# A change to a kernel

A Trainium2 kernel in raw Bass. Each change is traced through the code before it is run; then its result is given, and at the end why.

## The inputs

From the reference program:

~~~python
D_MODEL = 1024
BATCH = 1
SEQ = 512
DEPTH = 1
CONV_CH = D_MODEL // 2
CONV_WIDTH = 31
MLA_HEADS = 8
QK_NOPE = D_MODEL // 16
QK_ROPE = D_MODEL // 32
V_DIM = D_MODEL // 16
Q_LORA = 3 * D_MODEL // 8
KV_LORA = D_MODEL // 4
N_BRANCH = 2
IN_COLS = 2 * CONV_CH + Q_LORA + KV_LORA + QK_ROPE + N_BRANCH * D_MODEL
MEM_LEN = 256
X_HEADS = 4
X_HEAD_DIM = D_MODEL // 8
D_FF = 4 * D_MODEL
Q_BLOCK = 128
ROPE_THETA = 10000.0
EPS = 1e-6
CHUNK = 128
A_WIDTH = D_MODEL
A_GROUPS = 8
A_GROUP_DIM = A_WIDTH // A_GROUPS
N_HEADS = 16
HEAD_DIM = 64
B_WIDTH = N_HEADS * HEAD_DIM
DILATED_PATTERNS = ((128, 1), (512, 4), (2048, 16))
BLOCK = 128
N_BRANCHES = 2
NEG_INF = -1e30
IN_COLS_2 = 3 * A_WIDTH + 4 * B_WIDTH + N_BRANCHES * D_MODEL
_drawn_inputs = setup_inputs
def setup_inputs(seed=0):
    out = dict(first_inputs(seed))
    for name, value in second_inputs(seed + 1).items():
        if name != "x":
            out[name + "_2"] = value
    return out
def setup_inputs(seed=0):
    import zlib
    import numpy as np
    out = dict(_drawn_inputs(seed))
    spreads = {}
    factors = {'norm_mix_g': 6.6,
     'conv_b': 3.83,
     'conv_ln_g': 6.507,
     'conv_ln_b': 7.825,
     'q_norm_g': 8.0,
     'kv_norm_g': 8.0,
     'norm_xattn_g': 8.0,
     'norm_mem_g': 8.0,
     'norm_mlp_g': 8.065,
     'final_norm_g': 2.682,
     'b_s_2': 8.232,
     'g_v_2': 25.124}
    for name, (base, spread) in spreads.items():
        noise = np.random.default_rng([zlib.crc32(name.encode()), seed]).standard_normal(out[name].shape)
        drawn = base * np.exp(spread * noise) if base else spread * noise
        out[name] = __import__('jax').numpy.asarray(drawn.astype(out[name].dtype))
    for name, factor in factors.items():
        out[name] = (out[name] * factor).astype(out[name].dtype)
    return out
~~~

## The kernel

This version passes the check below. Parts that the changes do not touch are left out, as marked.

~~~python
from contextlib import ExitStack
import numpy as np
import concourse.bass as bass
from concourse import mybir
F32 = mybir.dt.float32
F32R = mybir.dt.float32r
I32 = mybir.dt.int32
ALU = mybir.AluOpType
ACT = mybir.ActivationFunctionType
AX_X = mybir.AxisListType.X
P = 128
S = 512
D = 1024
DT = D // P
QT = S // P
MEM = 256
CONV = 512
CT = CONV // P
TAPS = 31
PAD = TAPS - 1
HEADS = 8
NOPE, ROPE, VD = 64, 32, 64
QLORA, KVLORA = 384, 256
XH, XD = 4, 128
FF = 4096
# ... lines 26 to 30 left out
LINEAR_Q_SCALE = -float((NOPE + ROPE) ** -0.5)
CROSS_Q_SCALE = -float(XD ** -0.5)
DILATED_Q_SCALE = -0.125
VECS = [("norm_mix_g", 8), ("conv_b", 4), ("conv_ln_g", 4), ("conv_ln_b", 4), ("q_norm_g", 3), ("kv_norm_g", 2),
        ("norm_xattn_g", 8), ("norm_mem_g", 8), ("norm_mlp_g", 8), ("final_norm_g", 8), ("g_norm_2", 8),
        ("g_v_2", 8), ("g_final_2", 8)]
COL, NVEC = {}, 0
# ... lines 38 to 44 stand in the diff
CHUNK0, JOB0, NCHUNKS, NJOBS = {}, {}, 0, 0
for _name, _c, _j in PHASES:
    CHUNK0[_name], JOB0[_name] = NCHUNKS, NJOBS
    NCHUNKS += _c
    NJOBS += _j
NORMS = [("mix", 0), ("q", 3), ("kv", 2), ("conv", 4), ("mem", 0), ("xattn", 8), ("mlp", 8), ("second", 0),
# ... lines 51 to 63 left out
SPLITS = [("mix", 8, 0), ("q", 3, 1), ("kv", 2, 1), ("xattn", 8, 0), ("mlp", 8, 0), ("raw", 8, 0),
          ("second", 8, 1)]
U0, NORMED0, _t, _m = {}, {}, 0, 0
for _name, _n, _normed in SPLITS:
    U0[_name], NORMED0[_name] = _t, _m
    _t, _m = _t + _n, _m + _n * _normed
COUNTS = {n: (c, j) for n, c, j in PHASES}
# ... lines 71 to 76 stand in the diff
TWO_PI = (6.28125, 0.00193500518798828125, 2 * np.pi - 6.28125 - 0.00193500518798828125)
# ... lines 78 to 84 stand in the diff
    def __add__(self, k):
        return Idx(self.static + k, self.per, self.i)
    def times(self, m, k=0):
        v = self.static * m + k
        return v if self.i is None else v + (self.per * m) * self.i
    def v(self):
        return self.times(1)
    def half(self):
        assert self.per % 2 == 0
        return self.static // 2 if self.i is None else self.static // 2 + (self.per // 2) * self.i
    def slot(self, m):
        assert self.per % m == 0
        return self.static % m
def build(nc, a, out):
    ctx = ExitStack()
    with ctx:
        def sem(name):
            return ctx.enter_context(nc.semaphore(name))
        def sb(name, shape, dt=F32, stack=ctx):
            return stack.enter_context(nc.sbuf_tensor(name, shape, dt))
# ... lines 105 to 107 left out
        sc = [bank("sc0"), bank("sc1"), bank("sc2")]
        tr = [bank("tr0"), bank("tr1")]
        ob = bank("ob")
        uh = sb("uh", [P, DT, S], F32R)
        ul = sb("ul", [P, DT, S], F32R)
        st = ExitStack()
        cqh = sb("cqh", [P, 3, S], F32R, st)
        cql = sb("cql", [P, 3, S], F32R, st)
        ckh = sb("ckh", [P, 2, S], F32R, st)
        ckl = sb("ckl", [P, 2, S], F32R, st)
        conv = sb("conv", [P, CT + 1, S + PAD], stack=st)
# ... lines 119 to 124 left out
        st.enter_context(nc.sbuf_tensor("low_half", [P, 16 * S], F32))
# ... lines 126 to 129 left out
        gates = sb("gates", [P, 16, S], stack=st)
# ... lines 131 to 158 left out
        wh = sb("wh", [P, 4, 1024], F32R)
        wl = sb("wl", [P, 4, 1024], F32R)
# ... lines 161 to 164 left out
        cols = sb("cols", [P, NVEC])
        both = sb("both", [P, DT])
        taps = sb("taps", [P, CT * TAPS])
# ... lines 168 to 175 left out
        qt = sb("qt", [P, S])
        kt = sb("kt", [P, S])
        vtok = sb("vtok", [P, QT, P])
        ta, tb, tc, td, te = (sb(n, [P, S]) for n in ("ta", "tb", "tc", "td", "te"))
# ... lines 180 to 195 left out
        oh = sb("oh", [P, 4, S], F32R, st)
        ol = sb("ol", [P, 4, S], F32R, st)
        pa = sb("pa", [P, 1280], stack=st)
        pb = sb("pb", [P, 384], stack=st)
# ... lines 200 to 217 left out
        acc, z = conv[:, 0:CT, 0:S], conv[:, 1:CT + 1, :]
# ... lines 219 to 225 left out
        TOTAL = {"q": pt[:, 0:S], "kv": vtok[:].rearrange("p q d -> p (q d)")}
# ... lines 227 to 235 left out
        raw_landed = [sem("raw0_landed"), sem("raw1_landed")]
        swapped_landed, gating_landed = sem("swapped_landed"), sem("gating_landed")
        hi_made, lo_made = sem("hi_made"), sem("lo_made")
        chunk_entered = sem("chunk_entered")
        lin_ready = sem("lin_ready")
        lin_freed = [sem("lin0_freed"), sem("lin1_freed")]
# ... lines 242 to 248 left out
        u_made, u_high, u_low = sem("u_made"), sem("u_high"), sem("u_low")
        kr_ready, kr_placed = sem("kr_ready"), sem("kr_placed")
        z_made, tap_done = sem("z_made"), sem("tap_done")
        vtr_ready, vtok_placed = sem("vtr_ready"), sem("vtok_placed")
        bias_made = sem("bias_made")
        second_scores_ready = sem("second_scores_ready")
        probs_scaled, turned_ready = sem("probs_scaled"), sem("turned_ready")
        turned_act, turned_dve = sem("turned_copied_scalar"), sem("turned_copied_vector")
        scores_ready, logits_made, probs_made = sem("scores_ready"), sem("logits_made"), sem("probs_made")
        rden_made, o_high, o_low = sem("rden_made"), sem("o_high"), sem("o_low")
# ... lines 259 to 263 left out
        xs_ready, xmax_made, xp_made, xrden_made, xp_scaled = (
            sem(n) for n in ("xs_ready", "xmax_made", "xp_made", "xrden_made", "xp_scaled"))
        xpt_ready, xpt_act, xpt_dve = sem("xpt_ready"), sem("xpt_copied_scalar"), sem("xpt_copied_vector")
        xo_ready, xo_high, xo_low = sem("xo_ready"), sem("xo_high"), sem("xo_low")
        f_sq, f_high, f_low = sem("f_sq"), sem("f_high"), sem("f_low")
# ... lines 269 to 274 stand in the diff
        mlp_scaled, h_added = sem("mlp_scale_made"), sem("h_added")
        memsq_made, mem_scaled = sem("memsq_made"), sem("mem_rows_scaled")
        sums_cleared, minus_made = sem("sums_cleared"), sem("minus_made")
        hsq_made, hsq_added = sem("hsq_made"), sem("hsq_added")
        xmin_made, mem_high, mem_low = sem("xmin_made"), sem("mem_high"), sem("mem_low")
# ... lines 280 to 297 left out
        def wait(eng, s, v):
            if not isinstance(v, int) or v > 0:
                eng.wait_ge(s, v)
        def now(eng, v):
            return v if isinstance(v, int) else eng.snap(eng.to_reg(v))
        def phase(name, per_c=0, per_j=0, i=None):
            return Idx(CHUNK0[name], per_c, i), Idx(JOB0[name], per_j, i)
        def col(name, k=0):
            return cols[:, COL[name] + k:COL[name] + k + 1]
        def evacuated(eng, j):
            eng.wait_ge(lin_freed[j.slot(2)], (j + 2).half())
# ... lines 309 to 316 left out
        BC_READ.update(conv=(y_norm, CT), mlp=(mlp_scaled, 1), second=(rbc_made, 1),
                       final=(x1_made, DT))
        NTOK = {}
        WIDTH = {"q": QLORA, "kv": KVLORA, "conv": CONV}
        NTILES = dict(NORMS)
        SPLIT_TILES = {n: k for n, k, _ in SPLITS}
        SLOTS = {"mlp": (qt, kt)}
        KEYS = [P * (q + 1) for q in range(QT)]
        LOFF = [0, 128, 384, 768]
# ... lines 326 to 331 stand in the diff
        XN_BANKS = [sc[0], sc[1], sc[2], ob, tr[1], lin[1], tr[0], sc[0]]
        TURNED = ([(tr[0], 0), (tr[1], 0), (ob, 0), (tr[1], 384)], [(sc[0], 0), (sc[1], 0), (sc[2], 0), (sc[2], 256)])
        WEIGHTS = ([qt[:, 0:512], kt[:, 0:384], pts[:, 0:256], kt[:, 384:512]],
                   [pt[:, 0:512], pt[:, 512:896], pts[:, 256:512], pts[:, 512:640]])
        FIRST_WEIGHTS = ([pa[:, 0:512], pa[:, 512:896], pa[:, 896:1152], pa[:, 1152:1280]],
                         [pt[:, 0:512], pt[:, 512:896], pb[:, 0:256], pb[:, 256:384]])
        block = ctx.enter_context(nc.Block())
        @block.sync
        def _(sp):
            def view(w):
                return w.rearrange("(k p) m -> p k m", p=P)
            def place(c, k, m):
                at = now(sp, (c + -1).v())
                if not isinstance(at, int):
                    sp.wait_ge(lo_made, 1)
                wait(sp, lo_made, at)
                return raw[:, c.slot(2), 0:k * m].rearrange("p (k m) -> p k m", k=k)
            def load(c, w, first, k, m):
                src = view(w)[:, :, bass.ds(now(sp, first), m)]
                sp.dma_start(place(c, k, m), src).then_inc(raw_landed[c.slot(2)], 16)
            def load_rope(c, w, first, rope, k):
                half = ROPE // 2
                src, second, front = (view(w)[:, :, bass.ds(now(sp, at), n)] for at, n in
                                      ((first, 96), (rope + half, half), (rope, half)))
                dst = place(c, k, P)
                sp.dma_start(dst[:, :, 0:96], src).then_inc(raw_landed[c.slot(2)], 16)
                sp.dma_start(dst[:, :, 96:96 + half], second).then_inc(swapped_landed, 16)
                sp.dma_start(dst[:, :, 96 + half:P], front).then_inc(swapped_landed, 16)
            def stream(name, w, first, k, m):
                with sp.Fori(0, COUNTS[name][0] // 4) as i:
                    c, _ = phase(name, 4, 0, i)
                    for n in range(4):
                        load(c + n, w, first + m * n + (m * 4) * i, k, m)
            w_in, w_in2 = a["w_in"][0], a["w_in_2"][0]
# ... lines 366 to 369 left out
            c, _ = phase("latent")
            sp.wait_ge(x_landed[QT - 1], 16)
            for m in range(1, 5):
                if m == 2:
                    sp.dma_start(crows[:], a["conv_w"][0]).then_inc(taps_landed, 16)
                    sp.dma_start(consts[:], a["shape_consts"]).then_inc(consts_landed, 16)
                    sp.dma_start(qt[64:128, :].bitcast(I32), a["positions"][0].partition_broadcast(64))\
                        .then_inc(pos_landed, 16)
                load(c + m, w_in, 2 * CONV + P * m, DT, P)
            rope0 = 2 * CONV + QLORA + KVLORA
            load_rope(c + 5, w_in, rope0 - NOPE, rope0, DT)
            with sp.Fori(0, 2) as i:
# ... lines 382 to 393 stand in the diff
                if m == 3:
                    sp.wait_ge(y_tanh, CT)
                    sp.dma_start(memtok[:], a["mem"][0].rearrange("(q p) n -> p q n", p=P)).then_inc(mem_landed, 16)
                load(c + m, a["w_conv_out"][0], 256 * m, 4, 256)
            c, _ = phase("w_out")
            for m, (kind, n) in enumerate(W_ORDER):
                load(c + m, a["w_out"][0] if kind == "w" else a["w_xkv"][0], P * n, DT, P)
            stream("xq", a["w_xq"][0], 0, DT, P)
            c, _ = phase("xv")
            for m in range(4):
                sp.dma_start(place(c + m, 2, 512), view(a["w_xkv"][0])[:, 2 * m:2 * m + 2, XH * XD:2 * XH * XD])\
                    .then_inc(raw_landed[(c + m).slot(2)], 16)
            stream("xo", a["w_xo"][0], 0, 4, 256)
            for half in range(2):
                stream(f"up{half}", a["w_mlp1"][0], half * FF // 2, DT, P)
                with sp.Fori(0, 4) as i:
                    c, _ = phase(f"down{half}", 4, 0, i)
                    for m in range(4):
                        first = half * FF // 2 + (m % 2) * D
                        load(c + m, a["w_mlp2"][0][first:first + D, :], (m // 2) * P + (2 * P) * i, DT, P)
            for name, first in (("values", 5 * D), ("av", D)):
                c, _ = phase(name)
                for m in range(8):
                    k, n = 2 * (m % 4), first + 512 * (m // 4)
                    sp.dma_start(place(c + m, 2, 512), view(w_in2)[:, k:k + 2, n:n + 512])\
                        .then_inc(raw_landed[(c + m).slot(2)], 16)
            for i in range(PAIRS):
                c = phase("pairs")[0] + 7 * i
                for m, first in enumerate((3, 4, 0, 2, 6, 7, 8)):
                    load(c + m, w_in2, first * D + P * i, DT, P)
                    if m == 3:
                        weights, biases = a["w_s_2"][0][i], a["b_s_2"][0][i].partition_broadcast(P)
                        sp.wait_ge(mix_read, i + 1)
                        sp.dma_start(ws, weights).then_inc(gating_landed, 16)
                        sp.dma_start(bsb, biases).then_inc(gating_landed, 16)
# ... lines 429 to 432 left out
            c, _ = phase("w_out2")
# ... lines 434 to 444 left out
        def _(pool):
# ... lines 446 to 495 left out
        def _(pe):
# ... lines 497 to 506 left out
            def job(c, j, rows, xh_, xl_, n=S, before=None, between={}):
                o = open_job(j)[:, 0:n]
                wait(pe, lo_made, (c + 1).v())
                for k in range(rows):
                    if before is not None:
                        before(k)
                    if k in between:
                        between[k]()
                    ins = products(o, c.slot(4), k, 0, xh_[:, k, :], xl_[:, k, :], k == 0, k == rows - 1, P, k == 0)
                ins.then_inc(lin_ready, 1)
            def two_jobs(c, j, xh_, xl_, before=None, between=None):
                wait(pe, lo_made, (c + 1).v())
# ... lines 519 to 530 left out
            def turn_tile(dst, src, n=QT, idt=ident):
                for q in range(n):
                    ins = pe.transpose(dst[:, q * P:(q + 1) * P], src(q), idt[:])
                return ins
# ... lines 535 to 541 left out
            def broadcast(name):
# ... lines 543 to 545 left out
                pe.wait_ge(diag_made, k + 1)
                n = NTOK.get(name, S)
                pe.matmul(tr[0][:, 0:n], ones[:], te[:, 0:n], start=True, stop=True).then_inc(bc_ready, 1)
            def sum_added(*totals):
                for k, total in enumerate(totals):
                    for q in range(QT):
# ... lines 552 to 562 stand in the diff
            def scores_of_two(n0):
                wait(pe, logits_made, n0.times(4, 1))
                for q in range(QT):
                    o, n, tok = SBANK[q][1], KEYS[q], slice(q * P, (q + 1) * P)
                    for t, (queries, keys) in enumerate(((qh, kh), (ql, kh), (qh, kl))):
                        for banks, rows, ready in ((FIRST, slice(0, 64), scores_ready),
# ... lines 569 to 573 left out
            def turn_rows(n, banks, rows):
                for q in rows:
                    wait(pe, probs_scaled, n.times(4, q + 1))
                    for kb in range(q + 1):
                        b, o = banks[kb]
                        ins = pe.transpose(b[:, o + (q - kb) * P:o + (q - kb + 1) * P],
# ... lines 580 to 593 stand in the diff
            pe.wait_ge(start_made, 1)
            def turn_normed(q, f):
                return pe.transpose(XN_BANKS[f][:, q * P:(q + 1) * P], xn[:, q, f * P:(f + 1) * P], ident[:])
            def turn_late(f):
                pe.wait_ge(*((vec_copied, 1) if f == DT - 2 else (u_low, 1)))
                for q in range(QT):
                    ins = turn_normed(q, f)
                ins.then_inc(xt_ready, 1)
            def turn_bare(f):
                pe.wait_ge(*((u_low, DT) if f < 3 else (xt_copied, f - 2)))
                turn_tile(sc[f % 3], lambda q: xtok[:, q, f * P:(f + 1) * P]).then_inc(x_turned, 1)
            for q in range(QT):
                if q == QT - 1:
                    pe.wait_ge(vecs_landed, 16 * len(VECS))
                    pe.transpose(tr[0][:, 0:NVEC], vrows[0:NVEC, :], ident[0:NVEC, 0:NVEC]).then_inc(vec_ready, 1)
# ... lines 609 to 616 left out
            for m in range(6):
                if m == 0:
                    job(c, j, DT, uh, ul, before=tiles_of(u_low, U0["mix"]),
                        between={2: lambda: turn_late(DT - 1)})
# ... lines 621 to 641 left out
            for m in range(8):
                job(c + m, j + m, DT, uh, ul)
                if m == 0:
                    evacuated(pe, Idx(JOB0["latent"] + 5))
                    pe.wait_ge(start_made, SEL_MADE)
                    pe.matmul(sc[0][:], sel[64:128, :], logit[64:128, 0:S], start=True, stop=True).then_inc(kr_ready, 1)
# ... lines 648 to 679 stand in the diff
                pe.matmul(sc[0][:], ones[:], conv_total[:], start=True, stop=True).then_inc(mean_ready, 1)
            c, j = phase("mla_out")
            for m in range(4):
                two_jobs(c + m, j + 2 * m, oh, ol, tiles_of(o_low, 0) if m == 0 else None,
                         {0: sum_conv, 2: lambda: broadcast("conv")}.get(m))
                if m == 1:
# ... lines 686 to 689 left out
            def turn_memory(f):
# ... lines 691 to 693 left out
                turn_tile(sc[f % 3], lambda q: memtok[:, q, f * P:(f + 1) * P], 2).then_inc(mt_ready, 1)
            c, j = phase("w_out")
            for m, (kind, n) in enumerate(W_ORDER):
                if kind == "w":
                    job(c + m, j + m, DT, uh, ul, before=tiles_of(m_low, 0) if m == 0 else None,
                        between={k: lambda f=f: turn_memory(f) for k, f in MEM_TURNS.get(m, {}).items()})
# ... lines 700 to 711 left out
            def x_turn(hd):
                for b in range(2):
                    pe.wait_ge(xp_scaled, 2 * hd + b + 1)
                    wait(pe, (xpt_act, xpt_dve)[b], hd)
# ... lines 716 to 732 left out
            c, _ = phase("xv")
            for m in range(4):
                slot = (c + m).slot(4)
                pe.wait_ge(lo_made, (c + m + 1).v())
                for q in range(2):
                    tok = slice(q * P, (q + 1) * P)
# ... lines 739 to 814 left out
            c, _ = phase("av")
# ... lines 816 to 825 left out
            def weigh_pair(g):
                pe.wait_ge(turned_act, HEADS + 2 * g + 2)
                pe.wait_ge(turned_dve, 2 * g + 2)
                for kb in range(QT):
                    for p in range(2):
                        rows, at = slice(64 * p, 64 * p + 64), kb * P + 64 * p
# ... lines 832 to 834 left out
            def pair(c, j, g):
                n0, n1 = Idx(HEADS + 2 * g), Idx(HEADS + 2 * g + 1)
                def score():
                    evacuated(pe, j)
                    evacuated(pe, j + 1)
                    pe.wait_ge(av_taken, 2 * QT)
                    scores_of_two(n0)
# ... lines 842 to 882 left out
            c, _ = phase("w_out2")
            def token_rows(m, q):
                bank = ((sc[0], sc[1], sc[2], ob), (lin[0], lin[1], tr[0], tr[1]))[m // 4][q]
                slot, tok = (c + m).slot(4), slice(q * P, (q + 1) * P)
                for k in range(2):
# ... lines 888 to 891 left out
                    if q == 0 and k == 0:
                        ins.then_inc(chunk_entered, 1)
# ... lines 894 to 897 left out
            for m in range(6):
                pe.wait_ge(lo_made, (c + m + 1).v())
# ... lines 900 to 905 left out
            for q in range(QT):
                for m in (6, 7):
                    pe.wait_ge(lo_made, (c + m + 1).v())
                    token_rows(m, q)
        @block.scalar
        def _(act):
            for q in range(QT):
                act.dma_start(xtok[:, q, :], a["x"][0][q * P:(q + 1) * P, :]).then_inc(x_landed[q], 16)
            act.dma_start(raw[:, 0, :].rearrange("p (k m) -> p k m", k=DT),
                          a["w_in"][0].rearrange("(k p) m -> p k m", p=P)[:, :, 2 * CONV:2 * CONV + P])\
                .then_inc(raw_landed[0], 16)
            def split(c):
                if c.i is None and c.static >= NCHUNKS:
                    return
                size = chunk_size(c.static)
# ... lines 921 to 928 stand in the diff
                act.wait_ge(lin_ready, (j + 1).v())
                return lin[j.slot(2)]
            def to(j, dst, func, rows=slice(0, P), n=S, **kw):
                act.activation(dst, read(j)[rows, 0:n], func, **kw).then_inc(lin_freed[j.slot(2)], 1)
            def square(name, f, src):
                s, n = SQ0[name] + f, NTOK.get(name, S)
                dst = SLOTS.get(name, (ta, tb))[s % 2][:, 0:n]
                if f == 0:
                    dst = TOTAL.get(name, sq_total)[:, 0:n]
                elif f >= 3:
                    act.wait_ge(sq_added, ADD0[name] + f - 2)
                elif name == "kv":
                    act.wait_ge(sq_added, ADD0["kv"])
                act.activation(dst, src[:, 0:n], ACT.Square).then_inc(sq_made, 1)
            def norm_std(name):
                if NTILES[name]:
                    act.wait_ge(sq_summed, SUMMED[name])
                wait(act, rstd_made, NORM_NO[name])
                n = NTOK.get(name, S) // P
                act.activation(std[:, 0:n], tr[1][:, 0:n], ACT.Sqrt, bias=eps,
                               scale=1.0 / WIDTH.get(name, D)).then_inc(std_made, 1)
            def norm_high(name, dst):
                for f in range(SPLIT_TILES[name]):
                    u = U0[name] + f
                    act.wait_ge(u_made, NORMED0[name] + f + 1)
                    act.activation(dst[:, f, :], (tc, td)[u % 2][:], ACT.Copy).then_inc(u_high, 1)
            def gain_high(dst, src, gain):
                act.activation(dst, src, ACT.Identity, scale=gain).then_inc(u_high, 1)
            def exps(n):
                for q in range(QT):
                    wait(act, logits_made, n.times(4, q + 1 + 1))
                    p = logit[:, LOFF[q]:LOFF[q] + KEYS[q]]
                    act.activation(p, p, ACT.Exp, bias=nmax[:, q:q + 1], scale=-1.0, accum_out=den[:, q:q + 1])\
                        .then_inc(probs_made, 1)
            def o_split(f, at):
                wait(act, ob_ready, f.times(1, 1))
                act.activation(oh[:, at, :], ob[:], ACT.Copy).then_inc(o_high, 1)
# ... lines 966 to 974 left out
            for q in range(QT):
                act.wait_ge(x_landed[q], 16)
                wait(act, xsq_made, q)
# ... lines 978 to 986 left out
            for m in range(6):
# ... lines 988 to 992 left out
                if m < 4:
                    for f in (2 * m, 2 * m + 1):
                        act.wait_ge(x_turned, f + 1)
                        act.activation(h[:, f, :], sc[f % 3][:], ACT.Copy).then_inc(xt_copied, 1)
                if m == 3:
                    norm_std("q")
                    act.wait_ge(trig_arg, 1)
                    act.activation(trig[64:128, :], kt[64:128, :], ACT.Sin).then_inc(trig_made, 1)
# ... lines 1001 to 1003 left out
            for m in range(8):
                split(c + (m + 2))
                if m % 2 == 0:
                    to(j + m, z[:, m // 2, PAD:PAD + S], ACT.Copy, scale=0.5)
                else:
                    wait(act, z_made, m // 2 - 1)
# ... lines 1010 to 1047 stand in the diff
                square("conv", t, acc[:, t, :])
            split(c + 3)
            norm_std("conv")
            split(c + 4)
            for t in range(CT + 1):
                if t < CT:
# ... lines 1054 to 1056 left out
                    act.activation((ta, tb)[t % 2][:], y, ACT.Tanh, bias=hb[:, t:t + 1], scale=0.5).then_inc(y_tanh, 1)
                if t:
                    act.wait_ge(y_made, t)
                    act.activation(yh[:, t - 1, :], (tc, td)[(t - 1) % 2][:], ACT.Copy).then_inc(y_high, 1)
                if t == 3:
                    split(c + 5)
            c, _ = phase("conv_out")
            for m in range(4):
                split(c + (m + 2))
                if m == 1:
                    act.wait_ge(mem_landed, 16)
                    for q in range(2):
                        wait(act, memsq_made, q)
                        act.activation(mem_work, memtok[:, q, :], ACT.Square, accum_out=mem_sq[:, q:q + 1])\
                            .then_inc(memsq_made, 1)
                if m == 2:
                    act.wait_ge(memsq_made, 2)
                    act.wait_ge(rstd_made, NORM_NO["mem"])
                    act.activation(std[:, 0:2], mem_sq, ACT.Sqrt, bias=eps, scale=1.0 / D).then_inc(std_made, 1)
# ... lines 1076 to 1080 left out
                for f in (2 * m, 2 * m + 1):
                    act.wait_ge(m_made, f + 1)
                    act.activation(uh[:, f, :], (tc, td)[f % 2][:], ACT.Copy).then_inc(m_high, 1)
# ... lines 1084 to 1316 left out
        def _(dve):
            step = chain(dve, vector_steps)
            def lower(c):
                if c.i is None and c.static >= NCHUNKS:
                    return
                size = chunk_size(c.static)
                dve.wait_ge(hi_made, (c + 1).v())
                dve.tensor_tensor(wl[:, c.slot(4), 0:size], raw[:, c.slot(2), 0:size],
                                  wh[:, c.slot(4), 0:size].bitcast(F32), ALU.subtract).then_inc(lo_made, 1)
            def read(j):
                dve.wait_ge(lin_ready, (j + 1).v())
                return lin[j.slot(2)]
            def freed(ins, j):
                ins.then_inc(lin_freed[j.slot(2)], 1)
            def low(dst, whole, high, high_sem, k, low_sem):
                dve.wait_ge(high_sem, k)
                dve.tensor_tensor(dst, whole, high.bitcast(F32), ALU.subtract).then_inc(low_sem, 1)
# ... lines 1334 to 1362 left out
            def maxima(n, ready=scores_ready, banks=SECOND, scored=None):
                for q in range(QT):
                    at = now(dve, (n if scored is None else scored).times(3, SCORES_AT[q]))
                    dve.wait_ge(pool_made, 2)
                    wait(dve, ready, at)
                    o = SBANK[q][1]
                    dve.tensor_tensor_reduce(logit[:, LOFF[q]:LOFF[q] + KEYS[q]], banks[q][:, o:o + KEYS[q]],
                                             bias[:, S - KEYS[q]:S], 1.0, 3e38, ALU.add, ALU.min,
                                             nmax[:, q:q + 1]).then_inc(logits_made, 1)
# ... lines 1372 to 1411 left out
            def rope_arguments():
# ... lines 1413 to 1426 left out
                dve.scalar_tensor_tensor(ang, ang, c_a, tmp, ALU.mult, ALU.add).then_inc(trig_arg, 1)
            c, j = phase("latent")
            for m in range(6):
# ... lines 1430 to 1432 left out
                if m == 0:
                    dve.wait_ge(vec_ready, 2)
                    dve.tensor_copy(taps[:].rearrange("p (t w) -> p t w", t=CT),
                                    tr[1][:, 0:CT * 32].rearrange("p (t w) -> p t w", t=CT)[:, :, 0:TAPS])\
                        .then_inc(vec_copied, 1)
                if m == 3:
                    norm_diag("q")
            for m in range(3):
                evacuated(dve, j + m)
# ... lines 1442 to 1447 stand in the diff
            dve.tensor_copy(kt[64:128, :], sc[0][64:128, :]).then_inc(kr_placed, 1)
            norm_diag("kv")
            for m in range(1, 8):
                if m == 2:
                    for k in (3, 4):
                        evacuated(dve, Idx(JOB0["latent"] + k))
                    norm_apply("kv", "kv_norm_g", lambda f: cq[:, 3 + f, :], ckh, ckl)
                lower(c + (m + 2))
                if m % 2:
                    t = m // 2
                    evacuated(dve, j + (m - 1))
                    evacuated(dve, j + m)
# ... lines 1460 to 1505 stand in the diff
                freed(dve.scalar_tensor_tensor(g, g, 1.0, read(j + f)[:], ALU.add, ALU.mult), j + f)
            mla_out(0)
            dve.wait_ge(mean_ready, 1)
            dve.wait_ge(tap_done, CT * (TAPS + 1))
            for t in range(CT):
                dve.scalar_tensor_tensor(acc[:, t, :], sc[0][:], -1.0 / CONV, acc[:, t, :], ALU.mult, ALU.add)\
# ... lines 1512 to 1518 left out
            dve.wait_ge(centred, CT)
            dve.wait_ge(bc_ready, BC_NO["conv"] + 1)
# ... lines 1521 to 1527 left out
            for t in range(CT):
                dve.wait_ge(y_tanh, t + 1)
                wait(dve, y_low, t - 1)
# ... lines 1531 to 1601 left out
            c, _ = phase("xq")
# ... lines 1603 to 1912 left out
~~~

## The check

Each version is built for the chip and then run in the instruction-level simulator with its race detector on. The run must end, and the outputs must be finite and agree with the reference within bounds. A version can fail by a data race, a semaphore race, a deadlock, NaN or inf, wrong values, a read of memory that it has not written, or a refusal by the build. The simulator fills memory that was never written with NaN and refuses most reads of bytes that still belong to an earlier tile. The race detector takes semaphore waits and drains, with what follows from them, as order. Queue order serves between TensorE's matmuls and transposes, except in the row-tile case below; on another engine it does not order a compute instruction's write after an earlier compute instruction's read, whatever the distance. It also counts as data races, when nothing orders them, two engines on one PSUM bank and 32-partition quadrant, reads included; two matmuls from different row tiles of one tiling mode into one bank and quadrant; and two Pool instructions in which different Q7 cores both read or both write the same 16 partitions, the cores being counted from each operand's start partition. A wait on an engine's compute instruction covers its earlier compute instructions. Most reads of SBUF or PSUM bytes last written under another tensor's name are refused, padding included.

## Change 1, to the kernel above

~~~diff
--- before.py
+++ after.py
@@ -38,7 +38,7 @@
 for _name, _n in VECS:
     COL[_name] = NVEC
     NVEC += _n
-PHASES = [("latent", 6, 6), ("conv", 8, 8), ("heads", 32, 32), ("mla_out", 4, 8), ("conv_out", 4, 8),
+PHASES = [("latent", 6, 6), ("conv", 8, 8), ("mvalues", 1, 0), ("heads", 28, 28), ("mla_out", 4, 8), ("conv_out", 4, 8),
           ("w_out", 12, 12), ("xq", 4, 4), ("xv", 4, 0), ("xo", 4, 8), ("up0", 16, 16), ("down0", 16, 8), ("up1", 16, 16),
           ("down1", 16, 8), ("values", 8, 0), ("av", 8, 0),
           ("pairs", 56, 56), ("proj_b", 8, 8), ("proj_a", 8, 8), ("w_out2", 8, 0)]
@@ -71,6 +71,8 @@
 W_ORDER = (("w", 0), ("w", 1), ("w", 2), ("w", 3), ("w", 4), ("k", 0), ("w", 5), ("k", 1), ("w", 6), ("k", 2), ("w", 7),
            ("k", 3))
 MEM_TURNS = {0: {2: 0, 4: 1, 6: 2}, 1: {1: 3, 4: 4, 7: 5}, 2: {2: 6, 5: 7}}
+CONV_TAPS = (0, 0, 1, 2, 3, 3, 3, 0)
+HEAD_TAPS = (2, 2, 4, 6)
 NCONST = 4 + 16
 SEL_MADE = 7
 ROUND = 1.5 * 2.0 ** 23
@@ -78,7 +80,7 @@
 TWO_PI = tuple(float(v) for v in TWO_PI)
 def chunk_size(c):
     k = c - CHUNK0["heads"]
-    return 1024 if not 0 <= k < COUNTS["heads"][0] else (3 * P, 2 * P, 1024, 1024)[k % 4]
+    return 1024 if not 0 <= k < COUNTS["heads"][0] else (3 * P, 2 * P, 1024, 1024, 3 * P, 1024, 1024)[k % 7]
 class Idx:
     def __init__(self, static, per=0, i=None):
         self.static, self.per, self.i = static, per, i
@@ -269,6 +271,8 @@
         x1_made = sem("x1_made")
         g_square, g_poly, g_tanh = sem("gelu_square"), sem("gelu_poly"), sem("gelu_tanh")
         rbc_made = sem("rbc_made")
+        second_landed = sem("second_half_landed")
+        mvalues_ready, mvalues_taken = sem("mla_values_ready"), sem("mla_values_taken")
         values_ready, values_taken = sem("values_ready"), sem("values_taken")
         keys_placed = sem("keys_placed")
         qk_high = sem("queries_keys_high")
@@ -326,6 +330,7 @@
         SBANK = [(0, 0), (0, 128), (1, 0), (2, 0)]
         SCORES_AT = [1, 1, 2, 3]
         FIRST, SECOND = [tr[0], tr[0], tr[1], ob], [sc[0], sc[0], sc[1], sc[2]]
+        VALUE_BANKS = (sc[2], tr[0], tr[1], ob)
         X_BANKS = ((sc[0], sc[1]), (sc[2], ob))
         X_OUT = (sc[0], sc[1], sc[2], ob)
         X_TURNED = [xpt[:, 0, :, :], xpt[:, 1, :, :], late_xpt[:, 0, :, :], late_xpt[:, 1, :, :]]
@@ -382,12 +387,22 @@
                 c, _ = phase("conv", 4, 0, i)
                 for m in range(4):
                     load(c + m, w_in, (m % 2) * CONV + (m // 2) * P + (2 * P) * i, DT, P)
-            with sp.Fori(0, HEADS) as i:
-                c, _ = phase("heads", 4, 0, i)
-                load_rope(c, a["w_uq"][0], 96 * i, 96 * i + NOPE, 3)
-                load(c + 1, a["w_ukv"][0], P * i, 2, P)
-                for m in range(2):
-                    load(c + 2 + m, w_in, rope0 + ROPE + P * m + (2 * P) * i, DT, P)
+            w_ukv = a["w_ukv"][0].rearrange("(k p) (n e) -> p k n e", p=P, e=NOPE + VD)
+            def load_heads(c, heads, first, last):
+                dst = place(c, 2, 64 * (heads.stop - heads.start)).rearrange("p k (n e) -> p k n e", e=64)
+                for k, landed in ((0, raw_landed[c.slot(2)]), (1, second_landed)):
+                    sp.dma_start(dst[:, k, :, :], w_ukv[:, k, heads, first:last]).then_inc(landed, 16)
+            c, _ = phase("mvalues")
+            load_heads(c, slice(0, HEADS), NOPE, NOPE + VD)
+            for u in range(HEADS // 2):
+                c = phase("heads")[0] + 7 * u
+                load_rope(c, a["w_uq"][0], 192 * u, 192 * u + NOPE, 3)
+                load_heads(c + 1, slice(2 * u, 2 * u + 2), 0, NOPE)
+                for k, m in ((2, 0), (3, 1)):
+                    load(c + k, w_in, rope0 + ROPE + P * (4 * u + m), DT, P)
+                load_rope(c + 4, a["w_uq"][0], 192 * u + 96, 192 * u + 96 + NOPE, 3)
+                for k, m in ((5, 2), (6, 3)):
+                    load(c + k, w_in, rope0 + ROPE + P * (4 * u + m), DT, P)
             stream("mla_out", a["w_mla_out"][0], 0, 4, 256)
             c, _ = phase("conv_out")
             for m in range(4):
@@ -552,11 +567,11 @@
                         ins = pe.matmul(tr[1][:, 4 * k + q:4 * k + q + 1], total[:, q * P:(q + 1) * P], ones[:, 0:1],
                                         start=(k == 0 and q == 0), stop=True, skip_group_check=True)
                 ins.then_inc(added_summed, 1)
-            def scores(n):
+            def scores(n, keys):
                 wait(pe, logits_made, n.times(4, 1))
                 for q in range(QT):
                     b, o = SBANK[q]
-                    ins = pe.matmul(sc[b][:, o:o + KEYS[q]], qt[:, q * P:(q + 1) * P], kt[:, 0:KEYS[q]],
+                    ins = pe.matmul(sc[b][:, o:o + KEYS[q]], qt[:, q * P:(q + 1) * P], keys[:, 0:KEYS[q]],
                                     start=True, stop=True)
                     if q:
                         ins.then_inc(scores_ready, 1)
@@ -580,14 +595,14 @@
                                            logit[:, LOFF[q] + kb * P:LOFF[q] + (kb + 1) * P], ident[:])
                 if QT - 1 in rows:
                     ins.then_inc(turned_ready, 1)
-            def weigh_both(n1, weights, placed=None):
-                wait(pe, turned_act, n1.times(1, 1))
-                if placed is not None:
-                    wait(pe, turned_dve, placed)
+            def weigh_heads(u):
+                pe.wait_ge(turned_act, 2 * u + 2)
+                pe.wait_ge(mvalues_taken, QT)
                 for kb in range(QT):
                     for p in range(2):
-                        rows = slice(64 * p, 64 * p + 64)
-                        ins = pe.matmul(ob[rows, kb * P:S], vtok[:, kb, rows], weights[p][kb], start=kb == 0,
+                        rows, at = slice(64 * p, 64 * p + 64), kb * P + 64 * p
+                        values = gates[:, 12 + u, at:at + 64] if u < 3 else vtok[:, kb, rows]
+                        ins = pe.matmul(ob[rows, kb * P:S], values, FIRST_WEIGHTS[p][kb], start=kb == 0,
                                         stop=kb == QT - 1)
                 ins.then_inc(ob_ready, 1)
             pe.wait_ge(pool_made, 1)
@@ -648,32 +663,43 @@
                 if m == 1:
                     broadcast("kv")
             pe.wait_ge(u_low, U0["kv"] + 2)
-            pe.wait_ge(kr_placed, 1)
-            def head(c, j, n, p):
+            pe.wait_ge(kr_placed, 2)
+            c, _ = phase("mvalues")
+            pe.wait_ge(lo_made, (c + 1).v())
+            for q in range(QT):
+                tok = slice(q * P, (q + 1) * P)
+                for f in range(2):
+                    at = slice(512 * f, 512 * f + 512)
+                    ins = pe.matmul(VALUE_BANKS[q][:], ckh[:, f, tok], wh[:, c.slot(4), at], start=f == 0, stop=False)
+                    if q == 0 and f == 0:
+                        ins.then_inc(chunk_entered, 1)
+                    pe.matmul(VALUE_BANKS[q][:], ckl[:, f, tok], wh[:, c.slot(4), at], start=False, stop=False)
+                    ins = pe.matmul(VALUE_BANKS[q][:], ckh[:, f, tok], wl[:, c.slot(4), at], start=False, stop=f == 1)
+                ins.then_inc(mvalues_ready, 1)
+            def score(n, j):
+                evacuated(pe, j)
+                if n % 2 == 0:
+                    pe.wait_ge(keys_placed, n // 2 + 1)
+                else:
+                    evacuated(pe, j + -3)
+                if n == 0:
+                    pe.wait_ge(mvalues_taken, 1)
+                else:
+                    pe.wait_ge(turned_act, n)
+                scores(Idx(n), (kt, td)[n % 2])
+            def turns(n, *rows):
+                turn_rows(Idx(n), TURNED[1], rows)
+            for u in range(HEADS // 2):
+                c, j = phase("heads")
+                c, j, n = c + 7 * u, j + 7 * u, 2 * u
                 job(c, j, 3, cqh, cql)
                 job(c + 1, j + 1, 2, ckh, ckl)
-                def score():
-                    placed = now(pe, n.times(1, 1))
-                    evacuated(pe, j)
-                    pe.wait_ge(keys_placed, placed)
-                    if p:
-                        wait(pe, turned_act, n.times(1, 0))
-                    scores(n)
-                def turn_values():
-                    evacuated(pe, j + 1)
-                    turn_tile(tr[0], lambda kb: td[:, kb * P:(kb + 1) * P]).then_inc(vtr_ready, 1)
-                def turn_first():
-                    wait(pe, vtok_placed, n.times(1, 1))
-                    turn_rows(n, TURNED[1], (0, 1, 2))
-                between = {1: turn_first, 3: lambda: turn_rows(n, TURNED[1], (3,))}
-                if p:
-                    between[7] = lambda: weigh_both(n, FIRST_WEIGHTS)
-                job(c + 2, j + 2, DT, uh, ul, between={2: score, 5: turn_values})
-                job(c + 3, j + 3, DT, uh, ul, between=between)
-            with pe.Fori(0, HEADS // 2) as i:
-                c, j = phase("heads", 8, 8, i)
-                head(c, j, Idx(0, 2, i), 0)
-                head(c + 4, j + 4, Idx(1, 2, i), 1)
+                job(c + 2, j + 2, DT, uh, ul, between={2: lambda: score(n, j)})
+                job(c + 3, j + 3, DT, uh, ul, between={1: lambda: turns(n, 0, 1, 2), 3: lambda: turns(n, 3)})
+                job(c + 4, j + 4, 3, cqh, cql)
+                job(c + 5, j + 5, DT, uh, ul, between={3: lambda: score(n + 1, j + 4)})
+                job(c + 6, j + 6, DT, uh, ul, between={2: lambda: turns(n + 1, 0, 1, 2), 3: lambda: turns(n + 1, 3),
+                                                       7: lambda: weigh_heads(u)})
             def sum_conv():
                 pe.wait_ge(conv_added, CT - 1)
                 pe.wait_ge(turned_act, HEADS)
@@ -921,8 +947,13 @@
                 v = 16 * (c.static // 2 + 1)
                 act.wait_ge(raw_landed[c.slot(2)], v if c.i is None else v + (8 * c.per) * c.i)
                 if size == 3 * P or c.static == CHUNK0["latent"] + 5:
-                    v = 32 if size != 3 * P else 64 + 8 * (c.static - CHUNK0["heads"])
+                    unit, at = divmod(c.static - CHUNK0["heads"], 7)
+                    v = 32 if size != 3 * P else 64 + 32 * (2 * unit + at // 4)
                     act.wait_ge(swapped_landed, v if c.i is None else v + (8 * c.per) * c.i)
+                if size == 2 * P:
+                    act.wait_ge(second_landed, 32 + 16 * ((c.static - CHUNK0["heads"]) // 7))
+                elif c.static == CHUNK0["mvalues"]:
+                    act.wait_ge(second_landed, 16)
                 wait(act, chunk_entered, (c + -2).v())
                 act.activation(wh[:, c.slot(4), 0:size], raw[:, c.slot(2), 0:size], ACT.Copy).then_inc(hi_made, 1)
             def read(j):
@@ -1010,38 +1041,48 @@
                     to(j + m, (logit[:, 512:1024], pt[:, 0:512])[(m // 2) % 2], ACT.Tanh, scale=0.5)
                 if m == 2:
                     norm_high("kv", ckh)
-            def head(c, j, n, p, g):
-                split(c + 3)
-                act.activation(kt[0:64, :], read(j + 1)[0:64, :], ACT.Copy).then_inc(keys_placed, 1)
-                to(j + 1, td[:], ACT.Copy)
-                split(c + 4)
-                exps(n)
-                wait(act, rden_made, n.times(1, 1))
+            def weights(n, p):
+                wait(act, turned_ready, n + 1)
+                act.activation(FIRST_WEIGHTS[p][0], sc[0][:], ACT.Copy)
+                act.activation(FIRST_WEIGHTS[p][1], sc[1][:, 0:384], ACT.Copy)
+                act.activation((pa[:, 896:1280], pb[:])[p], sc[2][:, 0:384], ACT.Copy).then_inc(turned_act, 1)
+            def probabilities(n):
+                exps(Idx(n))
+                act.wait_ge(rden_made, n + 1)
                 for q in range(QT):
                     at = logit[:, LOFF[q]:LOFF[q] + KEYS[q]]
                     act.activation(at, at, ACT.Copy, scale=rden[:, q:q + 1]).then_inc(probs_scaled, 1)
-                wait(act, vtr_ready, n.times(1, 1))
-                act.activation(vtok[:, :, VD * p:VD * p + VD], tr[0][:].rearrange("p (q d) -> p q d", q=QT)[:, :, NOPE:P],
-                               ACT.Copy).then_inc(vtok_placed, 1)
+            c, j = phase("heads")
+            split(c + 1)
+            for q in range(QT):
+                act.wait_ge(mvalues_ready, q + 1)
+                tok = slice(q * P, (q + 1) * P)
+                act.activation(vtok[:, q, :], VALUE_BANKS[q][:, 384:512], ACT.Copy)
+                act.activation(gates[:, 12:15, tok], VALUE_BANKS[q][:, 0:384].rearrange("p (g d) -> p g d", g=3), ACT.Copy)\
+                    .then_inc(mvalues_taken, 1)
+                if q == 0:
+                    split(c + 2)
+            for u in range(HEADS // 2):
+                c, j = phase("heads")
+                c, j, n, g = c + 7 * u, j + 7 * u, 2 * u, 4 * u
+                split(c + 3)
+                act.activation(kt[0:64, :], read(j + 1)[0:64, :], ACT.Copy).then_inc(keys_placed, 1)
+                act.activation(td[0:64, :], read(j + 1)[64:128, :], ACT.Copy).then_inc(lin_freed[(j + 1).slot(2)], 1)
+                split(c + 4)
+                probabilities(n)
                 to(j + 2, gates[:, g, :], ACT.Tanh, scale=0.5)
                 split(c + 5)
-                wait(act, turned_ready, n.times(1, 1))
-                act.activation(FIRST_WEIGHTS[p][0], sc[0][:], ACT.Copy)
-                act.activation(FIRST_WEIGHTS[p][1], sc[1][:, 0:384], ACT.Copy)
-                act.activation((pa[:, 896:1280], pb[:])[p], sc[2][:, 0:384], ACT.Copy).then_inc(turned_act, 1)
+                weights(n, 0)
                 split(c + 6)
-            def two_heads(c, j, n, f, at):
-                head(c, j, n, 0, 4 * at)
-                to(j + 3, gates[:, 4 * at + 1, :], ACT.Tanh, scale=0.5)
-                head(c + 4, j + 4, n + 1, 1, 4 * at + 2)
-                o_split(f, at)
-                to(j + 7, gates[:, 4 * at + 3, :], ACT.Tanh, scale=0.5)
-            split(phase("heads")[0] + 2)
-            with act.Fori(0, HEADS // 2 - 1) as i:
-                two_heads(*phase("heads", 8, 8, i), Idx(0, 2, i), Idx(0, 1, i), i)
-            c, j = phase("heads")
-            g = HEADS // 2 - 1
-            two_heads(c + 8 * g, j + 8 * g, Idx(2 * g), Idx(g), g)
+                to(j + 3, gates[:, g + 1, :], ACT.Tanh, scale=0.5)
+                split(c + 7)
+                split(c + 8)
+                probabilities(n + 1)
+                to(j + 5, gates[:, g + 2, :], ACT.Tanh, scale=0.5)
+                split(c + 9)
+                weights(n + 1, 1)
+                o_split(Idx(u), u)
+                to(j + 6, gates[:, g + 3, :], ACT.Tanh, scale=0.5)
             c, _ = phase("mla_out")
             for t in range(CT):
                 act.wait_ge(centred, t + 1)
@@ -1442,6 +1483,25 @@
             norm_apply("q", "q_norm_g", lambda f: cq[:, f, :], cqh, cql)
             dve.wait_ge(trig_made, 1)
             freed(dve.tensor_tensor(logit[:, 0:S], read(j + 5)[:], trig[:], ALU.mult), j + 5)
+            def tap(t, w):
+                zt, at = z[:, t, w:w + S], (acc[:, t, :], te[:])[w % 2]
+                tap_ = taps[:, TAPS * t + w:TAPS * t + w + 1]
+                if w == 0:
+                    return dve.tensor_scalar(at, zt, tap_, col("conv_b", t), ALU.mult, ALU.add)
+                if w == 1:
+                    return dve.tensor_scalar(at, zt, tap_, None, ALU.mult)
+                return dve.scalar_tensor_tensor(at, zt, tap_, at, ALU.mult, ALU.add)
+            tapped = [0]
+            def some_taps(count):
+                for k in range(tapped[0], tapped[0] + count):
+                    t, w = divmod(k, TAPS + 1)
+                    if w == 0:
+                        dve.wait_ge(z_made, t + 1)
+                    if k:
+                        dve.wait_ge(tap_done, k - (1 < w < TAPS))
+                    ins = tap(t, w) if w < TAPS else dve.tensor_tensor(acc[:, t, :], acc[:, t, :], te[:], ALU.add)
+                    ins.then_inc(tap_done, 1)
+                tapped[0] += count
             c, j = phase("conv")
             lower(c + 2)
             dve.wait_ge(kr_ready, 1)
@@ -1460,46 +1520,35 @@
                     th = (logit[:, 512:1024], pt[:, 0:512])[t % 2]
                     zt = z[:, t, PAD:PAD + S]
                     dve.scalar_tensor_tensor(zt, th, 1.0, zt, ALU.add, ALU.mult).then_inc(z_made, 1)
+                if m == 2:
+                    dve.tensor_copy(td[64:128, :], kt[64:128, :]).then_inc(kr_placed, 1)
+                some_taps(CONV_TAPS[m])
             dve.wait_ge(z_made, CT)
             dve.wait_ge(pool_made, 2)
-            def head(c, j, n, p, run):
+            def head(n, j, chunks):
                 freed(dve.scalar_tensor_tensor(qt[:], read(j)[:], LINEAR_Q_SCALE, trig[:], ALU.mult, ALU.mult), j)
-                lower(c + 3)
-                run(0)
-                maxima(n)
-                run(1)
-                wait(dve, probs_made, n.times(4, 4))
+                lower(chunks[0])
+                some_taps(HEAD_TAPS[0])
+                maxima(Idx(n))
+                some_taps(HEAD_TAPS[1])
+                dve.wait_ge(probs_made, 4 * n + 4)
                 dve.reciprocal(rden, den).then_inc(rden_made, 1)
-                lower(c + 4)
-                run(2)
-                lower(c + 5)
-                run(3)
-                lower(c + 6)
-            def two_heads(c, j, t, n):
-                def tap(w):
-                    zt, at = z[:, t, w % TAPS:w % TAPS + S], (acc[:, t, :], te[:])[w % 2]
-                    k = (TAPS + 1) * t + w
-                    tap_ = taps[:, bass.ds(TAPS * t + w % TAPS, 1)]
-                    if w:
-                        dve.wait_ge(tap_done, k - (1 < w < TAPS))
-                    if w == 0:
-                        ins = dve.tensor_scalar(at, zt, tap_, cols[:, bass.ds(COL["conv_b"] + t, 1)], ALU.mult, ALU.add)
-                    elif w == 1:
-                        ins = dve.tensor_scalar(at, zt, tap_, None, ALU.mult)
-                    elif w < TAPS:
-                        ins = dve.scalar_tensor_tensor(at, zt, tap_, at, ALU.mult, ALU.add)
-                    else:
-                        ins = dve.tensor_tensor(acc[:, t, :], acc[:, t, :], te[:], ALU.add)
-                    ins.then_inc(tap_done, 1)
-                for p, cuts in ((0, (0, 2, 4, 8, 16)), (1, (16, 18, 20, 24, TAPS + 1))):
-                    head(c + 4 * p, j + 4 * p, n + p, p, lambda k: [tap(w) for w in range(cuts[k], cuts[k + 1])])
-                low(ol[:, t, :], ob[:], oh[:, t, :], o_high, (Idx(t) if isinstance(t, int) else Idx(0, 1, t)).times(1, 1),
-                    o_low)
-            lower(phase("heads")[0] + 2)
-            with dve.Fori(0, CT - 1) as i:
-                two_heads(*phase("heads", 8, 8, i), i, Idx(0, 2, i))
+                lower(chunks[1])
+                some_taps(HEAD_TAPS[2])
+                lower(chunks[2])
+                some_taps(HEAD_TAPS[3])
+                for c in chunks[3:]:
+                    lower(c)
             c, j = phase("heads")
-            two_heads(c + 8 * (CT - 1), j + 8 * (CT - 1), CT - 1, Idx(2 * (CT - 1)))
+            lower(c + 1)
+            lower(c + 2)
+            some_taps(TAPS + 1 - sum(CONV_TAPS) - 16)
+            for u in range(HEADS // 2):
+                c, j = phase("heads")
+                c, j = c + 7 * u, j + 7 * u
+                head(2 * u, j, [c + k for k in (3, 4, 5, 6)])
+                head(2 * u + 1, j + 4, [c + k for k in (7, 8, 9)])
+                low(ol[:, u, :], ob[:], oh[:, u, :], o_high, u + 1, o_low)
             c, j = phase("mla_out")
             def mla_out(f):
                 g = gates[:, DT + f, :]
~~~

### Trace

1. Hunks in order.
 - PHASES: `heads` falls from 32 to 28 chunks and jobs; `mvalues` (1 chunk, 0 jobs) goes before it.
 - Constants: `CONV_TAPS`, `HEAD_TAPS`. `chunk_size` now goes by k % 7.
 - Semaphores: `second_landed`, `mvalues_ready`, `mvalues_taken`. `VALUE_BANKS` = sc[2], tr[0], tr[1], ob.
 - sync: `load_heads` issues two DMAs per chunk; the head loads are unrolled.
 - PE: `scores(n, keys)`, `weigh_heads(u)`, the value matmuls, seven jobs per pair of heads.
 - ACT: waits in `split`; evacuation into `vtok` and `gates[:, 12:15]`; keys go to `kt` and `td`.
 - DVE: `some_taps`, a copy of rope keys into `td[64:128]`, and `head` unrolled.

2. Chunk and job parity. CHUNK0: latent 0, conv 6, mvalues 14, heads 15, mla_out 43 (46 before). JOB0: heads 14, mla_out 42 (46 before). Is `half()` still legal? `Idx.half` uses static // 2 when i is None. `evacuated(j)` waits for `lin_freed[j%2]` >= (j+2)//2; for job 15 that is 8 on slot 1, the jobs 1, 3, ..., 15, which is right. Later phases using Fori start at chunks of another parity: mla_out 43, xq 43+4+8+12=67, xo 67+4+4=75, up0 79. `slot` is static % m with per 4, so an odd start is consistent. For `place`, the wait is on c-1, linear. In `split`, `v = 16 * (c.static // 2 + 1)` counts earlier chunks in one slot: for c=15, 16*8 = 128 covers chunks 1..15 odd. Correct for any parity provided each chunk increments `raw_landed` by 16 exactly once.

3. Jobs of later phases: 42 is even, as 46 was; two_jobs keep their slot pairing. The `jobs` totals stay even. Chunk parity changed only for code that hard-codes slots, and the printed code uses `c.slot`.

4. Does `load_heads` overload one semaphore? k=0 goes to `raw_landed[slot]` and k=1 to `second_landed`. For mvalues (chunk 14) `second_landed` is 16; pair u gives 32+16u. ACT waits 16 at `CHUNK0["mvalues"]` and `32 + 16 * ((c.static - 15) // 7)` for size 2*P; chunk 16+7u gives (1+7u)//7 = u. Right. Could two DMAs in flight share `second_landed`? Chunk 16's DMA needs place(16): `lo_made` >= 15, so chunk 14 has been split and its DMAs landed. The same holds for raw.

5. Swapped counts. Latent's load_rope gives 32. Head rope chunks are k%7 = 0 and 4, with `64 + 32*(2*unit + at // 4)`: unit 0, at 0 gives 64; at 4 gives 96; unit 1 at 0 gives 128. Two earlier DMAs share the semaphore with two increments of 16 and the wait covers the full total. The next rope chunk is at least 3 chunks later, after `lo_made`. Exact.

6. `chunk_size`: at 0: 384, at 1: 256, then 1024s, at 4: 384. Chunk 14 gives k=-1, hence 1024. Loads: mvalues is 2 x 512 = 1024; keys 2 x 128 = 256; rope 3 x 128. In `load_heads`, dst `p k (n e)`, `dst[:, k, :, :]` is [P, n, 64], the source `w_ukv[:, k, heads, first:last]` is [P, n, 64]. The row of w_ukv is 8 x 128 = 1024 wide with nope then V, and e = 128. Shapes match.

7. Order of raw reuse by the DVE. `lower` runs once per chunk in order? Conv m=1..7 lowers c+3..c+9 = 9..15; with c+2=8 first. So chunk 14 (m=6) and 15 (m=7) are lowered in conv. Then c=15: lower(16), lower(17). u=0: head chunks 18, 19, 20, 21; second 22, 23, 24. u=1 (c=22): 25, 26, 27, 28; 29, 30, 31. u=3 (c=36): 39..42; 43, 44, 45. Formerly heads ended at c+6 = chunk 46+2-1+... = two chunks into mla_out after the last head; now mla_out's 43, 44, 45 are lowered. Previously the last head began at 14+28=42 and lowered through 48, with mla_out at 46: 46, 47, 48. The same three.

8. ACT splits: conv m=0..7 splits 8..15 (c+2..c+9). Then heads split(16), split(17) after q=0. u: split c+3, 4, 5, 6, 7, 8, 9 = 18..24; u=1 25..31; u=3 39..45. Formerly the last head split up to c+6 = 48, again mla_out+2. Consistent with `split(c + 3)` in mla_out.

9. Split waits: `chunk_entered >= c-2` for slot of 4? `wait(act, chunk_entered, (c + -2).v())`: chunk c needs `wh[c%4]`, freed by chunk c-4; entry into chunk c-3 follows on the PE queue. Value c-2 means chunks 0..c-3 entered. mvalues gives one `chunk_entered`, on its first matmul, matching one per job. The increment's matmul completes after all earlier ones on the queue, since matmuls end in program order.

10. Deadlock check, start of heads. ACT split(16) needs `chunk_entered` >= 14: chunk 13 entered, conv m=7. Fine. split(17) needs 15: mvalues entered, and it precedes q=0's evacuation. DVE lower(17) follows. PE: `kr_placed >= 2` first. DVE copies `td[64:128]` in conv m=2, after `norm_apply("kv")` under `if m == 2`. norm_apply uses (tc, td) as whole slots: `(tc, td)[u % 2]`. U0: mix 0..7, q 8..10, kv 11, 12. So kv f=0 uses td, f=1 uses tc. ACT's `norm_high("kv")` reads td for f=0, and the DVE low pass reads it. Does the copy into td[64:128] wait for ACT's read of td? `low` waits on `high_sem` (u_high). norm_apply ends, presumably, with lows for both tiles, each waiting on u_high, so ACT's read precedes the copy; the low's own read of td on the DVE must also be ordered before the write. The body of norm_apply is left out, so this rests on `chain` (`step = chain(dve, vector_steps)`) or its waits.

11. In m=2 then the order is norm_apply, lower(c+4), and the `if m == 2` copy. `lower` waits on `hi_made >= c+5`, an ACT instruction. `to`... ACT at m=2: split(c+4) first, then `norm_high`; so hi_made does not cover norm_high, but u_high does. For an own-engine write after read by the DVE on td: `low` of f=0 reads td; then tc's low, lower, copy. Queue order alone is not order for the detector. Something must wait on `u_low` or `lo_made`. Does `chain` do it? Its definition is left out. In the old code the writer of td was ACT (`to(j + 1, td[:])`), after PE-derived waits. In the old code `tensor_copy(kt[64:128])`... uses `kr_ready`. Does any wait on the DVE between cover it? With `some_taps(CONV_TAPS[1]=0)` and m=2's count 1 placed after the copy, none. m=2's `if m % 2` skips. `lower(c + 4)` waits `hi_made >= 11`, ACT split(10), which waits `chunk_entered >= 8`: PE entering chunk 7, unrelated to u_low. So the copy's order after low's td read depends on norm_apply's hidden body.

12. Does the copy also read `kt[64:128]` written by the DVE? That write had `.then_inc(kr_placed, 1)`; the copy has no printed wait on kr_placed. A same-engine read after write needs a semaphore according to the Trainium skill on VectorE (the DRAIN does not make it safe). Between the two: `norm_diag("kv")` and `norm_apply`, several instructions with waits. A wait that covers it: norm_apply waits for `bc_ready` by PE broadcast("kv"), which waits `diag_made`, an increment from norm_diag, a DVE instruction after the kt copy; a wait on an engine's compute instruction covers its earlier compute instructions. So PE's `diag_made` wait → bc_ready → DVE closes the read. That transitive chain closes it.

13. Same method for td: which DVE instruction after td's low is waited for? td's f=0 low comes before f=1's mult or after it. In the mult pass over f, u_made of f=1... only if low(0) precedes a later chain. The q pass has the same pattern with slots of two: writing slot f%2 at f+2 requires low f done, likely `wait(dve, u_low, ...)`. For kv with two tiles no such reuse occurs within the call. Afterwards td was next written by ACT in the old code. Undecided from printed lines.

14. PE banks for mvalues: sc[2], tr[0], tr[1], ob. Are earlier readers done? tr[0] held the kv broadcast, read by norm_apply; `u_low >= U0["kv"] + 2` covers it. tr[1] held sums read by ACT Sqrt, covered by the same chain. sc[2] and ob: used in turn_bare and XN_BANKS in latent; `x_turned` evacuations (xt_copied) precede conv on ACT. sc[0] held kr, covered by `kr_placed`. Closed through `lo_made` of chunk 14.

15. Is `ckh` complete? u_low wait 13 covers both. The last-f stop=True is on ckh x wl. `mvalues_ready` follows each q. Output [128 tokens, 512]: columns 64*head; 384:512 are heads 6, 7 in vtok[:, q, :]; 0:384 are pairs 0..2, each 128, into `gates[:, 12+g, tok]`. weigh_heads reads `gates[:, 12+u, kb*128+64p]` for u<3 and `vtok[:, kb, rows]` for u=3. Correct.

16. vtok is TOTAL["kv"]; its sums were read by PE earlier, before rstd. gates rows 12..15 are gate slots for u=3: ACT writes g=12 at u=3 after `probabilities(6)`. PE weigh for u=0 reads row 12; weigh u=2 reads 14. ACT's write of row 12 at u=3 follows o_split(2), which waits ob_ready 3. Closed. Dtype: both F32 with FIRST_WEIGHTS F32; sound.

17. score(0): `evacuated(j)` for qt by the DVE, `keys_placed >= 1`, `mvalues_taken >= 1`. Scores write sc[0], sc[1], sc[2]; q=0 values sat in sc[2], taken at 1. Score n=1: `evacuated(j+4-3 = j+1)` covers td[0:64]; `evacuated(j+4)` covers qt; `turned_act >= 1` frees sc. td[64:128] by kr_placed. ACT's td[0:64] write reads lin[64:128] across partitions, 64 wide, a shift by quadrants on ScalarE. At u=1 the td and kt overwrite: kt readers, scores(2u-2), td scores(2u-1) finished by logits chain. ACT passed weights, turned_ready. Closed.

18. lin_freed for j+1: one increment, by the second activation; the first read `keys_placed` precedes it. qt is written by DVE head(n+1) after scores n: maxima(n) waited scores_ready. trig read: fine.

19. weigh_heads waits turned_act 2u+2 and writes ob; DVE low(u-1) must have read ob. At u=1, PE reaches weigh after job c+6 whose `lo_made` >= c+7=29 was lowered after u=0's low. ob at u=0 was values q=3: mvalues_taken 4. Deadlock test: PE job c+6=21 needs lower(21), in head(0) chunks[3]; at key 7 needs weights(1), which needs only turned_ready, earlier. split(c+8=23) needs chunk_entered 21+... c-2 = 21: chunk 20 entered, job c+5 whose key 3 holds score(1). ACT's probabilities(1) follow split(23); job c+5's start needs lo_made 21. split(c+9=24) needs 22: chunk 21 entered. turns come after entry; weights(1) after split(24). Good. DVE lower(22) wants split(22), needing chunk 19 entered; then maxima for head 1 comes after head(1)'s qt and lower(22): PE in job 19 waits nothing on it.

20. Taps: CONV_TAPS sum 12; then 32-12-16 = 4; 8 heads x 14 = 112; 12+4+112 = 128 = CT*32. tap at m needs z_made t+1 for t=0: first at m=2, z_made at m=1. acc aliases conv[:,0], z starts conv[:,1]: acc t overwrites z t-1, read by taps with tap_done k waited at w=0 (k - 0). te[1] reuse is after te's kv diagonal, read by PE broadcast → bc_ready, closed. ACT writes z tile slots at m even: conv rows 1..4, while acc 0 writes row 0. pad zeros were made earlier. ACT's Tanh halves `pt`/`logit` unaffected.

21. Weighing: the arithmetic, banks and waits close. The one place left open is the `td[64:128]` copy against the kv low's read of td. The riskiest access is that copy; PE's read is closed by `pe.wait_ge(kr_placed, 2)`. No printed line shows a failure, so a pass is forecast, with a data race on td as the next likeliest.

Verdict before the run: it passes the check (chance of passing: 66 in 100).

### Result

The version failed with a data race.

~~~text
RaceCondition: Single-core race (core 0)
WRITE(td) without proper synchronization with prior op READ(td) which is DVE instruction #76, but this WRITE is only synchronized with DVE instructions through #75.
Prior Instruction I-9205 : DVE TensorTensor wait:S[u_high]>=12 out=[dt.float32r@ckl_set:[[1024, 128], [1, 512]]] in=[dt.float32@td_set:[[512, 128], [1, 512]], dt.float32@ckh_set:[[1024, 128], [1, 512]]] op=AluOpType.subtract  update:S[u_low]++1
Current Instruction I-9211 : DVE TensorCopy out=[dt.float32@td_set+32768:[[512, 64], [1, 512]]] in=[dt.float32@kt_set+32768:[[512, 64], [1, 512]]]  update:S[kr_placed]++1
~~~

## Trying a fix

Steps 10, 11 and 13 found this gap. The prior op subtracts from `td` into `ckl` after `u_high` >= 12 and increments `u_low`; the current op is the new `td[64:128]` copy, ordered only through #75. A DVE wait on `u_low` is missing. Similarly, `some_taps` now reads padding before `dve.wait_ge(pool_made, 2)`, likely its guard.

~~~diff
--- before.py
+++ after.py
@@ -1522,4 +1522,6 @@
                     dve.scalar_tensor_tensor(zt, th, 1.0, zt, ALU.add, ALU.mult).then_inc(z_made, 1)
                 if m == 2:
+                    dve.wait_ge(u_low, U0["kv"] + 2)
+                    dve.wait_ge(pool_made, 2)
                     dve.tensor_copy(td[64:128, :], kt[64:128, :]).then_inc(kr_placed, 1)
                 some_taps(CONV_TAPS[m])
~~~

`U0["kv"] + 2` is 13, the count after both kv subtractions, so the `td` read ends before the copy writes. ACT's `norm_high` precedes those subtractions and needs nothing after the copy, so this wait should not deadlock. The earlier `pool_made` wait also puts the first tap behind the pool's work; its risk is a left-out pool step that needs later conv work. Races in the early taps or unrolled heads may still have been hidden. Chance of passing: 77 in 100.

The patched version passed the check.

The run confirms the `u_low` wait; the patched version was not run on a chip. The wait cures the reported race and keeps the whole change. A count of 12 would cover the `td` read, so 13 also holds the copy for the tile 1 subtraction. The `pool_made` wait guesses at left-out pool code. No run showed a fault there or tested that wait alone, and it also orders the copy, which the report does not ask for.

## Why change 1 failed

The rule comes from the check: on VectorE, queue order does not place a write after an earlier read; a wait or a drain must. `low` waits only on its high semaphore, and `lower(c + 4)` only on `hi_made`, an ACT event.

The old kernel had no such DVE write. ACT wrote td by `to(j + 1, td[:], ACT.Copy)`, after PE had passed `pe.wait_ge(u_low, U0["kv"] + 2)`.

On a chip (not run), harm is unlikely: the Trainium skill calls VectorE a strict FIFO, and the tile 1 low and `lower` stand between. This is an inference from that order, not a measurement.

The trace in hindsight. Steps 10 and 11 found the exact pair and stated that queue order would not serve. Step 13 then left it "Undecided from printed lines", and step 21 said "No printed line shows a failure". That was the error: the forecast of a pass rested on the unseen body of `norm_apply` supplying the order. No printed line between the call and the copy waits on `u_low`, and before the change DVE had no td write there to need one.

Step 21 is right that `pe.wait_ge(kr_placed, 2)` closes PE's read. That orders PE's later read after the copy, not the copy after the earlier low.

Step 2 miscounts: conv_out has 4 chunks (8 is its jobs), so xq starts at 43+4+4+12 = 63, xo at 71 and up0 at 75. All are still odd, so its conclusion stands. Step 12's closing of kt agrees with the message, since the ordering through #75 reaches past the kt copy. Step 20's "pad zeros were made earlier" rests on left-out lines.

To carry over. When a change adds a write, on an engine other than TensorE, into a tile that the same engine read earlier, look for a drain between the two, or for a wait, direct or through another engine, on that read's own increment or on that of a later compute instruction of that engine that still comes before the write. A wait by the consumer of the new data does not supply it.
